# A change to a kernel

A Trainium2 kernel in raw Bass. Each change is traced through the code before it is run; then its result is given, and at the end why.

## The inputs

From the reference program:

~~~python
D_MODEL = 1024
BATCH = 1
SEQ = 1024
DEPTH = 2
DEC_BATCH = 1
DEC_SEQ = 64
PAST_LEN = 1024
CHUNK = 64
N_A = DEPTH // 2
N_B = DEPTH - N_A
N_DENSE = (DEPTH + 1) // 2
N_MOE = DEPTH // 2
HK = 8
HV = 16
DK = 128
DV = 128
QK_DIM = HK * DK
V_DIM = HV * DV
CONV_CH = 2 * QK_DIM + V_DIM
CONV_W = 4
A_PROJ = CONV_CH + V_DIM + 2 * HV
HQ = 16
HKV = 4
HD = 64
GQ = HQ // HKV
WINDOW = 128
ROT_DIM = HD // 4
ROPE_THETA = 500000.0
D_FF = 2816
N_EXPERTS = 8
TOP_K = 2
EPS = 1e-6
kernel_name = 'streaming_yoco_gdn_swa_moe_step'
_drawn_inputs = setup_inputs
def setup_inputs(seed: int = 0) -> dict:
    key = jax.random.key(seed)
    ks = jax.random.split(key, 32)
    f32 = jnp.float32
    nrm = lambda k, s, sc: jax.random.normal(k, s, f32) * sc
    win_c = min(WINDOW, PAST_LEN)
    dt = jnp.exp(jax.random.uniform(ks[10], (N_A, HV), f32, np.log(1e-3), np.log(1e-1)))
    return {
        'x_prompt': nrm(ks[0], (BATCH, SEQ, D_MODEL), 1.0),
        'x_sample': nrm(ks[1], (DEC_BATCH, DEC_SEQ, D_MODEL), 1.0),
        'cache_conv': nrm(ks[2], (N_A, DEC_BATCH, CONV_W - 1, CONV_CH), 1.0),
        'state_delta': nrm(ks[3], (N_A, DEC_BATCH, HV, DK, DV), DK ** -0.5),
        'cache_k': nrm(ks[4], (DEC_BATCH, win_c, HKV, HD), 1.0),
        'cache_v': nrm(ks[5], (DEC_BATCH, win_c, HKV, HD), 1.0),
        'norm_attn': 1.0 + nrm(ks[6], (DEPTH, D_MODEL), 0.05),
        'norm_ffn': 1.0 + nrm(ks[7], (DEPTH, D_MODEL), 0.05),
        'gdn_w_in': nrm(ks[8], (N_A, D_MODEL, A_PROJ), D_MODEL ** -0.5),
        'gdn_w_conv': nrm(ks[9], (N_A, CONV_W, CONV_CH), CONV_W ** -0.5),
        'gdn_a_log': jnp.log(jax.random.uniform(ks[11], (N_A, HV), f32, 1.0, 16.0)),
        'gdn_dt_bias': dt + jnp.log(-jnp.expm1(-dt)),
        'gdn_o_norm': 1.0 + nrm(ks[12], (N_A, DV), 0.05),
        'gdn_w_out': nrm(ks[13], (N_A, V_DIM, D_MODEL), V_DIM ** -0.5),
        'kv_norm': 1.0 + nrm(ks[14], (D_MODEL,), 0.05),
        'w_kv': nrm(ks[15], (D_MODEL, 2 * HKV * HD), D_MODEL ** -0.5),
        'swa_w_q': nrm(ks[16], (N_B, D_MODEL, HQ * HD), D_MODEL ** -0.5),
        'swa_sinks': nrm(ks[17], (N_B, HQ), 1.0),
        'swa_w_o': nrm(ks[18], (N_B, HQ * HD, D_MODEL), (HQ * HD) ** -0.5),
        'ffn_w1': nrm(ks[19], (N_DENSE, D_MODEL, D_FF), D_MODEL ** -0.5),
        'ffn_w3': nrm(ks[20], (N_DENSE, D_MODEL, D_FF), D_MODEL ** -0.5),
        'ffn_w2': nrm(ks[21], (N_DENSE, D_FF, D_MODEL), D_FF ** -0.5),
        'moe_router': nrm(ks[22], (N_MOE, D_MODEL, N_EXPERTS), D_MODEL ** -0.5),
        'moe_w1': nrm(ks[23], (N_MOE, N_EXPERTS, D_MODEL, D_FF), D_MODEL ** -0.5),
        'moe_w3': nrm(ks[24], (N_MOE, N_EXPERTS, D_MODEL, D_FF), D_MODEL ** -0.5),
        'moe_w2': nrm(ks[25], (N_MOE, N_EXPERTS, D_FF, D_MODEL), D_FF ** -0.5),
        'final_norm': 1.0 + nrm(ks[26], (D_MODEL,), 0.05),
    }
def setup_inputs(seed=0):
    import zlib
    import numpy as np
    out = dict(_drawn_inputs(seed))
    spreads = {}
    factors = {'swa_sinks': 8.0}
    for name, (base, spread) in spreads.items():
        noise = np.random.default_rng([zlib.crc32(name.encode()), seed]).standard_normal(out[name].shape)
        drawn = base * np.exp(spread * noise) if base else spread * noise
        out[name] = __import__('jax').numpy.asarray(drawn.astype(out[name].dtype))
    for name, factor in factors.items():
        out[name] = (out[name] * factor).astype(out[name].dtype)
    return out
~~~

## The kernel

This version passes the check below. Parts that the changes do not touch are left out, as marked.

~~~python
from contextlib import ExitStack
import numpy as np
import concourse.bass as bass
from concourse import mybir
F32 = mybir.dt.float32
I32 = mybir.dt.int32
U32 = mybir.dt.uint32
ACT = mybir.ActivationFunctionType
ALU = mybir.AluOpType
AX = mybir.AxisListType
P = 128
D = 1024
KD = D // P
PROMPT = 1024
SAMPLE = 64
TOK = PROMPT + SAMPLE
CHUNK = 64
TILES = [(s, min(P, TOK - s)) for s in range(0, TOK, P)]
NT = len(TILES)
BLK = [(0, 384), (384, 384), (768, 320)]
EPS = 1e-6
HK, HV, DK, DV = 8, 16, 128, 128
# ... lines 23 to 25 left out
CONV_W = 4
HIST = CONV_W - 1
PADW = HIST + PROMPT + HIST + SAMPLE
GROUPS = 4
GH = HV // GROUPS
GK = HK // GROUPS
HQ, HKV, HD = 16, 4, 64
WINDOW = 128
D_FF = 2816
KF = D_FF // P
NE = 8
# ... lines 37 to 44 stand in the diff
N_COL = 4
def constants():
    j, i = np.indices((P, P))
    same = j // CHUNK == i // CHUNK
    c = np.zeros((N_CONST, P, P), np.float32)
    c[C_ID] = j == i
    c[C_ONES] = 1
    c[C_INCL] = same & (j <= i)
    c[C_LAST] = same & (j % CHUNK == CHUNK - 1)
    r, f = j % HD, i % HD
# ... lines 55 to 60 stand in the diff
    tail[:, 0:NE] = NE - np.arange(NE)
    tail[:, NE] = np.arange(P)
    return np.concatenate([c.transpose(1, 0, 2).reshape(P, N_CONST * P), tail], axis=1)
def rope_tables():
    half = HD // 8
    inv = np.power(np.float32(500000.0), -np.arange(half, dtype=np.float32) * np.float32(2.0) / np.float32(2 * half))
    pos = np.concatenate([np.arange(PROMPT), 1024 + np.arange(SAMPLE)]).astype(np.float32)
    ang = (pos[:, None] * inv.astype(np.float32)[None, :]).astype(np.float32)
    t = np.zeros((2, P, TOK), np.float32)
    t[0] = 1
    for h in range(2):
# ... lines 72 to 75 left out
PRE = 1
class Stage:
# ... lines 78 to 82 left out
    def sb(self, name, shape, dt=F32):
        return self.stack.enter_context(self.nc.sbuf_tensor(f"{self.name}_{name}", shape, dt))
    def ps(self, name, shape, dt=F32):
        return self.stack.enter_context(self.nc.psum_tensor(f"{self.name}_{name}", shape, dt))
    def sem(self, name, pre=True):
        s = self.stack.enter_context(self.nc.semaphore(f"{self.name}_{name}"))
        self.sems.append(s)
        if pre:
            self.pre.append(s)
        return s
# ... lines 93 to 97 left out
    def __exit__(self, *exc):
        if exc[0] is None:
# ... lines 100 to 102 left out
class Chain:
    def __init__(self, eng, sem, base=0):
        self.eng, self.sem, self.base, self.n = eng, sem, base, 0
    def __call__(self, ins):
        self.n += 1
        ins.then_inc(self.sem, 1)
        self.eng.wait_ge(self.sem, PRE + self.base + self.n)
def hold(eng, passed):
    eng.sem_inc(passed, 1)
def load_stage(nc, m, io):
    with Stage(nc, "load") as st:
# ... lines 114 to 119 left out
        small, xl = st.sem("small_loaded"), [st.sem(f"frames_loaded{i}") for i in range(2)]
        turned, copied, gturn, mset = st.sem("tile_turned"), st.sem("tile_copied"), st.sem("gains_turned"), st.sem("eps_set")
        tiles_x = [io["x_prompt"][0, s:s + n, :] if s < PROMPT else io["x_sample"][0, :, :] for s, n in TILES]
        with st.block() as block:
# ... lines 124 to 140 left out
            def _(pe):
                pe.wait_ge(small, PRE + 16 * 11)
                ident = m["const"][:, 0:P]
# ... lines 144 to 200 left out
def gates_stage(nc, m, hT, io):
    NB = NT * HV
    with Stage(nc, "gates") as st:
# ... lines 204 to 212 left out
        cum, turned, emptied, stored, own = (st.sem(s) for s in ("cumulated", "turned", "emptied", "stored", "vector_own"))
        cst = lambda n: m["const"][:, n * P:(n + 1) * P]
# ... lines 215 to 273 left out
                dve.tensor_copy(m["cols"][:, :, :, K_GC], gc[:, :, :])
                dve.tensor_copy(m["cols"][:, :, :, K_BETA], beta[:, :, :])
                dve.wait_ge(av, PRE + 5)
                dve.scalar_tensor_tensor(out=m["cols"][:, :, :, K_NGB], in0=t0[:, :, :], scalar=-1.0, in1=beta[:, :, :], op0=ALU.mult, op1=ALU.mult)
# ... lines 278 to 282 left out
def project_stage(nc, m, hT, io, g):
    qk, vT, zT = m["qk"], m["vT"], m["zT"]
# ... lines 285 to 287 left out
    with Stage(nc, "proj") as st:
# ... lines 289 to 302 left out
        with st.block() as block:
# ... lines 304 to 339 left out
            def _(act):
                def empty(t):
                    act.wait_ge(done, PRE + t + 1)
                    if t < NC:
# ... lines 344 to 348 left out
                        act.activation(xpad[:, t % 2, PADW - SAMPLE:PADW], pm[:, t % 2, 2, 256:320], ACT.Copy).then_inc(emptied, 1)
                    else:
                        act.activation(zT[:, t - NC, 0:768].rearrange("p (b c) -> p b c", b=2), pm[:, t % 2, 0:2, 0:384], ACT.Silu)
                        act.activation(zT[:, t - NC, 768:TOK], pm[:, t % 2, 2, 0:320], ACT.Silu).then_inc(emptied, 1)
                def silu(i):
                    act.wait_ge(conved, PRE + i + 1)
                    act.activation(dest[i][:, 0:PROMPT], acc[:, i % 2, 0:PROMPT], ACT.Silu)
                    act.activation(dest[i][:, PROMPT:TOK], acc[:, i % 2, PROMPT + HIST:PADW - HIST], ACT.Silu).then_inc(silued, 1)
# ... lines 357 to 368 left out
            def _(dve):
                def unit(i):
                    dve.wait_ge(emptied, PRE + NM + i + 1)
                    v(dve.reciprocal(root[:, i % 2, 0:TOK], root[:, i % 2, 0:TOK]))
                    dve.scalar_tensor_tensor(out=qk[:, i, :], in0=qk[:, i, :], scalar=DK ** -0.5 if i < GK else 1.0, in1=root[:, i % 2, 0:TOK],
                                             op0=ALU.mult, op1=ALU.mult).then_inc(united, 1)
                v = Chain(dve, own)
                dve.tensor_copy(cw[:, :, 0:2], m["convw"][:, :, bass.ds(2 * g, 2)])
                dve.tensor_copy(cw[:, :, 2:4], m["convw"][:, :, bass.ds(2 * g + 8, 2)])
                v(dve.tensor_copy(cw[:, :, 4:8], m["convw"][:, :, bass.ds(4 * g + 16, 4)]))
                PW = PADW - HIST
                for i in range(NC):
# ... lines 381 to 384 left out
                    v(dve.tensor_scalar(acc[:, i % 2, 0:PW], xpad[:, i % 2, 0:PW], cw[:, 0, i:i + 1], None, ALU.mult))
                    for j in range(1, CONV_W):
                        op = dve.scalar_tensor_tensor(out=acc[:, i % 2, 0:PW], in0=xpad[:, i % 2, j:j + PW], scalar=cw[:, j, i:i + 1],
                                                      in1=acc[:, i % 2, 0:PW], op0=ALU.mult, op1=ALU.add)
                        if j < CONV_W - 1:
                            v(op)
                    op.then_inc(conved, 1)
                for i in range(4):
                    if i == 0:
                        dve.wait_ge(conved, PRE + NC)
                        dve.wait_ge(silued, PRE + NC)
                        dve.wait_ge(tails, PRE + NC)
                    if i >= 2:
                        dve.wait_ge(done, PRE + NM + i - 1)
                    dve.tensor_tensor(xpad[:, i % 2, 0:TOK], qk[:, i, :], qk[:, i, :], ALU.mult).then_inc(squared, 1)
# ... lines 400 to 432 stand in the diff
                sp.dma_start(S[:, 0, :, :], io["state_delta"][0, 0, bass.ds(GH * g, GH)].rearrange("h k v -> k h v")).then_inc(e["state_loaded"], 16)
                sp.wait_ge(e["s_new"], PRE + 2 * last_t + 1)
                sp.dma_start(io["delta_s"][0, 0, bass.ds(GH * g, GH)].rearrange("h k v -> k h v"), S[:, 1, :, :]).then_inc(e["last_stored"], 16)
# ... lines 436 to 609 stand in the diff
        w = st.sb("w", [P, GH, D])
        sq, root = st.sb("sq", [P, 2, TOK]), st.sb("root", [P, 2, TOK])
        pm = st.ps("pm", [P, 2, 3, 512])
        wl, squared, summed, rooted, inverted, normed, gated, added = (st.sem(s) for s in (
            "w_loaded", "squared", "summed", "rooted", "inverted", "normed", "gated", "added"))
        with st.block() as block:
            @block.sync
            def _(sp):
                sp.dma_start(w[:, :, :], io["gdn_w_out"][0][bass.ds(g * GH * DV, GH * DV), :].rearrange("(k p) c -> p k c", p=P)).then_inc(wl, 16)
            @block.gpsimd
            def _(pool):
                for h in range(GH):
                    if h >= 2:
                        pool.wait_ge(summed, PRE + h - 1)
                    pool.tensor_tensor(sq[:, h % 2, :], oT[:, h, :], oT[:, h, :], ALU.mult).then_inc(squared, 1)
            @block.tensor
            def _(pe):
                for h in range(GH):
# ... lines 628 to 630 left out
                    for b, (c, n) in enumerate(BLK):
                        last = pe.matmul(pm[:, h % 2, b, 0:n], m["const"][:, C_ONES * P:(C_ONES + 1) * P], sq[:, h % 2, c:c + n], start=True, stop=True)
# ... lines 633 to 644 left out
            def _(act):
                for h in range(GH):
# ... lines 647 to 649 left out
                    for b, (c, n) in enumerate(BLK):
                        last = act.activation(root[:, h % 2, c:c + n], pm[:, h % 2, b, 0:n], ACT.Sqrt, bias=m["eps"][:, :], scale=1.0 / DV)
                    last.then_inc(rooted, 1)
            @block.vector
            def _(dve):
                for h in range(GH):
# ... lines 656 to 658 left out
                    dve.scalar_tensor_tensor(out=oT[:, h, :], in0=oT[:, h, :], scalar=m["gains"][:, G_ONORM:G_ONORM + 1], in1=root[:, h % 2, :],
                                             op0=ALU.mult, op1=ALU.mult).then_inc(normed, 1)
                    dve.wait_ge(normed, PRE + h + 1)
                    dve.tensor_tensor(oT[:, h, :], oT[:, h, :], zT[:, h, :], ALU.mult).then_inc(gated, 1)
                for t in range(KD):
# ... lines 664 to 666 left out
                    dve.tensor_tensor(xT[:, t, 768:TOK], xT[:, t, 768:TOK], pm[:, t % 2, 2, 0:320], ALU.add).then_inc(added, 1)
def tails_stage(nc, m, io):
    with Stage(nc, "tails") as st:
        rows = st.sb("rows", [HIST * 32, 2, P])
        pt = st.ps("pt", [HIST * 32, 2, P])
        turned, copied, stored = st.sem("turned"), st.sem("copied"), st.sem("stored")
# ... lines 673 to 690 left out
def ffn_up_stage(nc, m, hT, hid, w1, w3):
    with Stage(nc, "ffnup") as st:
# ... lines 693 to 698 left out
        with st.block() as block:
# ... lines 700 to 718 left out
            def _(act):
                with act.Fori(0, KF) as f:
                    act.wait_ge(a_done, PRE + f + 1)
                    act.wait_ge(gated, PRE + f)
                    two, rest = blocks3(silu)
# ... lines 724 to 726 left out
            def _(dve):
                with dve.Fori(0, KF // 2) as i:
                    for u in range(2):
                        dve.wait_ge(used[u], PRE + i + 1)
                        dve.wait_ge(silued, PRE + 2 * i + u + 1)
                        two, rest = blocks3(hid[:, bass.ds(2 * i + u, 1), :].rearrange("p o t -> p (o t)"))
# ... lines 733 to 735 left out
def add_product_stage(nc, m, name, src, kt, load, parts=1):
    xT = m["xT"]
    with Stage(nc, name) as st:
# ... lines 739 to 743 left out
        with st.block() as block:
# ... lines 745 to 762 left out
            def _(dve):
                with dve.Fori(0, KD // 2) as i:
                    for u in range(2):
                        dve.wait_ge(done[u], PRE + i + 1)
                        two, rest = blocks3(xT[:, bass.ds(2 * i + u, 1), :].rearrange("p o t -> p (o t)"))
# ... lines 768 to 772 left out
KV_T = HKV * HD // P
VS = KEYS // CHUNK
def heads_stage(nc, m, name, hT, n_tiles, rotated, dests, loads, io):
    with Stage(nc, name) as st:
# ... lines 777 to 782 left out
        rope_l, done, copied, turned, rot, ready = (st.sem(s) for s in ("rope_loaded", "tile_summed", "tile_copied", "swapped", "rotate_step", "tile_ready"))
        with st.block() as block:
# ... lines 785 to 812 left out
            def _(act):
                for t in range(n_tiles):
# ... lines 815 to 817 left out
                    two, rest = blocks3(raw[:, t % 2, :])
# ... lines 819 to 821 left out
            def _(dve):
                dve.wait_ge(rope_l, PRE + 16)
                step = Chain(dve, rot)
                for t in range(n_tiles):
                    if t < rotated:
                        dve.wait_ge(turned, PRE + t + 1)
                        two, rest = blocks3(sn)
# ... lines 829 to 843 left out
def values_stage(nc, m, kT, vT, v128, io):
    with Stage(nc, "values") as st:
# ... lines 846 to 849 left out
        loaded, turned, copied, kturned, kcopied, stored = (st.sem(s) for s in ("loaded", "v_turned", "v_copied", "k_turned", "k_copied", "stored"))
        wins = [(s, (s - 2) * CHUNK, P) for s in range(2, 17)] + [(17, PROMPT - CHUNK, CHUNK), (VS - 1, PROMPT, SAMPLE)]
        ident = m["const"][:, 0:P]
# ... lines 853 to 893 left out
def attend_stage(nc, m, qT, kT, v128, aT):
    SPAN = WINDOW + CHUNK
    with Stage(nc, "attend") as st:
        qs, ks, vs = st.sb("qs", [P, 8, CHUNK]), st.sb("ks", [P, KV_T, SPAN]), st.sb("vs", [P, 2, HKV * HD])
# ... lines 898 to 902 left out
        ps = st.ps("scores", [P, HKV, 512])
        pt = st.ps("turned", [P, 2, 4, P])
# ... lines 905 to 908 left out
        passed = st.sem("passed")
        ident = m["const"][:, 0:P]
# ... lines 911 to 1040 left out
def route_stage(nc, m, hT, io, r):
    ramp, pidx = m["const"][:, N_CONST * P:N_CONST * P + NE], m["const"][:, N_CONST * P + NE:N_CONST * P + NE + 1]
    with Stage(nc, "route") as st:
        wr = st.sb("wr", [P, KD, NE])
        hrow = st.sb("hrow", [P, 2, D])
        lg, one, two, tmp, tmp2, offs, rank = (st.sb(n, [P, NT, NE]) for n in ("lg", "one", "two", "tmp", "tmp2", "offs", "rank"))
# ... lines 1047 to 1055 left out
        turned, h_copied = st.sem("turned"), st.sem("h_copied")
# ... lines 1057 to 1173 left out
def expert_stage(nc, m, io, r):
# ... lines 1175 to 1177 left out
    with Stage(nc, "experts") as st:
# ... lines 1179 to 1188 left out
        zero_set, tail_zeroed, passed = st.sem("zero_set"), st.sem("tail_zeroed"), st.sem("passed")
        one = lambda n: st.sem(n)
        two = lambda n: [st.sem(f"{n}{u}") for u in range(2)]
        ids_l, gathered = st.sem("ids_loaded", pre=False), st.sem("gathered", pre=False)
        turned, t_copied, y_stored = one("turned"), one("turn_copied"), one("y_stored")
# ... lines 1194 to 1202 left out
        with st.block() as block:
# ... lines 1204 to 1232 left out
            def _(pe):
                ident = m["const"][:, 0:P]
# ... lines 1235 to 1317 left out
def final_stage(nc, m, io, r):
    outs = [io["y_prompt"][0, s:s + n, :] if s < PROMPT else io["y_sample"][0, :, :] for s, n in TILES]
    with Stage(nc, "final") as st:
# ... lines 1321 to 1325 left out
        g_loaded, turned, mixed, step, squared, rooted, ready = (st.sem(n) for n in ("gain_loaded", "turned", "mixed", "vector_step", "squared", "rooted", "ready"))
# ... lines 1327 to 1377 left out
def moe_stages(nc, m, io):
# ... lines 1379 to 1381 left out
    with nc.sbuf_tensor("gate", [P, TOP_K, NT], F32) as gate, nc.sbuf_tensor("slot", [P, TOP_K, NT], U32) as slot, \
            nc.sbuf_tensor("jobs", [P, 16], I32) as jobs:
        r = {"gate": gate, "slot": slot, "jobs": jobs}
        with nc.sbuf_tensor("h_moe", [P, KD, TOK], F32) as hT:
# ... lines 1386 to 1424 left out
def build(nc, io):
    with ExitStack() as keep:
        sb = lambda name, shape, dt=F32: keep.enter_context(nc.sbuf_tensor(name, shape, dt))
        m = {"const": sb("const", [P, CONST_W]), "gains": sb("gains", [P, N_GAINS]), "convw": sb("convw", [P, CONV_W, 32]),
             "hist": sb("hist", [P, HIST, 32]), "tail": sb("tail", [P, 2, HIST, 32]), "eps": sb("eps", [P, 1]),
             "gdn_a_log": sb("a_log", [P, HV]), "gdn_dt_bias": sb("dt_bias", [P, HV]), "swa_sinks": sb("sinks", [P, HQ]),
             "xT": sb("xT", [P, KD, TOK])}
        m["rows_dram"] = nc.dram_tensor("decay_rows", (2, HV, TOK), F32).ap()
        load_stage(nc, m, io)
        with nc.sbuf_tensor("cols", [P, NT, HV, N_COL], F32) as cols, nc.sbuf_tensor("hT", [P, KD, TOK], F32) as hT:
# ... lines 1435 to 1437 left out
            with nc.Fori(0, GROUPS) as g, nc.sbuf_tensor("vT", [P, GH, TOK], F32) as vT, nc.sbuf_tensor("zT", [P, GH, TOK], F32) as zT:
                m["vT"], m["zT"] = vT, zT
                with nc.sbuf_tensor("qk", [P, 2 * GK, TOK], F32) as qk:
# ... lines 1441 to 1453 left out
    for n, shape in OUTPUTS:
# ... lines 1455 to 1458 left out
~~~

## The check

Each version is built for the chip and then run in the instruction-level simulator with its race detector on. The run must end, and the outputs must be finite and agree with the reference within bounds. A version can fail by a data race, a semaphore race, a deadlock, NaN or inf, wrong values, a read of memory that it has not written, or a refusal by the build. The simulator fills memory that was never written with NaN and refuses most reads of bytes that still belong to an earlier tile. The race detector takes semaphore waits and drains, with what follows from them, as order. Queue order serves between TensorE's matmuls and transposes, except in the row-tile case below; on another engine it does not order a compute instruction's write after an earlier compute instruction's read, whatever the distance. It also counts as data races, when nothing orders them, two engines on one PSUM bank and 32-partition quadrant, reads included; two matmuls from different row tiles of one tiling mode into one bank and quadrant; and two Pool instructions in which different Q7 cores both read or both write the same 16 partitions, the cores being counted from each operand's start partition. A wait on an engine's compute instruction covers its earlier compute instructions. Most reads of SBUF or PSUM bytes last written under another tensor's name are refused, padding included.

## Change 1, to the kernel above

~~~diff
--- before.py
+++ after.py
@@ -37,8 +37,8 @@
 G_ATTN0, G_ATTN1, G_FFN0, G_FFN1, G_KV, G_FINAL, G_ONORM = 0, 8, 16, 24, 32, 40, 48
 N_GAINS = 49
 LEVELS = (1, 2, 4, 8, 16, 32)
-C_ID, C_ONES, C_INCL, C_LAST, C_ROT, C_STRICT = 0, 1, 2, 3, 4, 5
-C_LVL = 6
+C_ID, C_ONES, C_INCL, C_LAST, C_ROT, C_STRICT, C_NID = 0, 1, 2, 3, 4, 5, 6
+C_LVL = 7
 N_CONST = C_LVL + len(LEVELS)
 CONST_W = N_CONST * P + 16
 K_GC, K_BETA, K_NGB, K_KDEC = 0, 1, 2, 3
@@ -55,6 +55,7 @@
     half = HD // 8
     c[C_ROT] = (j // HD == i // HD) * ((f < half) * (r == f + half) * -1.0 + ((f >= half) & (f < 2 * half)) * (r == f - half))
     c[C_STRICT] = j < i
+    c[C_NID] = j % CHUNK == i
     for n, s in enumerate(LEVELS):
         c[C_LVL + n] = (j // (2 * s) == i // (2 * s)) & (j % (2 * s) < s) & (i % (2 * s) >= s)
     tail = np.zeros((P, 16), np.float32)
@@ -400,33 +401,68 @@
                     if i >= 1:
                         unit(i - 1)
                 unit(3)
+ORDER = ("stage", "R0", "scores", "R1", "level0", "R2", "x1", "d1", "R3", "x2", "d2", "R4", "x3", "d3", "R5", "x4", "d4", "x5", "d5")
+def in_order(steps, rec, prep):
+    for what in ORDER:
+        if what[0] == "R":
+            c, part = divmod(int(what[1]), 3)
+            if rec is not None and c * CHUNK < rec[2]:
+                steps[f"R{part}"](rec[0], rec[1], c)
+        elif prep is not None:
+            t, par, n = prep
+            if what[0] in "xd":
+                steps[what[0]](t, par, n, int(what[1]))
+            else:
+                steps[what](t, par, n)
+def delta_tiles(eng, steps):
+    in_order(steps, None, (0, 0, P))
+    with eng.Fori(0, NT // 2 - 1) as i:
+        for u in range(2):
+            in_order(steps, (2 * i + u, u, P), (2 * i + u + 1, 1 - u, P))
+    in_order(steps, (NT - 3, 0, P), (NT - 2, 1, P))
+    in_order(steps, (NT - 2, 1, P), (NT - 1, 0, SAMPLE))
+    in_order(steps, (NT - 1, 0, SAMPLE), None)
 def delta_stage(nc, m, io, g):
     qk, vT = m["qk"], m["vT"]
     with Stage(nc, "delta") as st:
-        gcB, betaB = st.sb("gcB", [P, GH, TOK]), st.sb("betaB", [P, GH, TOK])
-        kst, qst, vst = st.sb("kst", [P, GK, P]), st.sb("qst", [P, GK, P]), st.sb("vst", [P, GH, P])
-        cst, egl = st.sb("cst", [P, GH, N_COL]), st.sb("egl", [P, GH, 2])
-        dec, attn, at, eg, qg, kd, vb, T, TT, Xs, rhs, vn = (st.sb(n, [P, GH, P]) for n in (
-            "dec", "attn", "at", "eg", "qg", "kd", "vb", "T", "TT", "Xs", "rhs", "vn"))
+        gb = st.sb("gb", [P, 2, 2, GH, P])
+        kst, qst, vst = st.sb("kst", [P, 2, GK, P]), st.sb("qst", [P, 2, GK, P]), st.sb("vst", [P, GH, P])
+        cst, egl = st.sb("cst", [P, 2, GH, N_COL]), st.sb("egl", [P, 2, GH, 2])
+        attn, qg, kd, vb, TT = (st.sb(n, [P, 2, GH, P]) for n in ("attn", "qg", "kd", "vb", "TT"))
+        dec, at, eg, X, rhs, vn = (st.sb(n, [P, GH, P]) for n in ("dec", "at", "eg", "X", "rhs", "vn"))
+        Tn, TTn, Xn = (st.sb(n, [P, GH, CHUNK]) for n in ("Tn", "TTn", "Xn"))
         BT = st.sb("BT", [P, 2, GH, P])
         S = st.sb("S", [P, 2, GH, DV])
-        b_turn = st.ps("turn", [P, 2, GH, P])
-        b_score, b_x, b_d, b_dt, b_ks, b_vn = (st.ps(n, [P, GH, P]) for n in ("score", "x", "d", "dt", "ks", "vnew"))
-        names = ("rows_loaded", "s_zeroed", "kq_staged", "v_staged", "cols_staged", "turned", "scored", "diffs", "dexp", "eg_ready",
+        b_vturn, b_score, b_x, b_ks, b_vn, b_s = (st.ps(n, [P, GH, P]) for n in ("vturn", "score", "x", "ks", "vnew", "supd"))
+        b_d = st.ps("d", [P, 2, GH, CHUNK])
+        b_o = st.ps("o", [P, 2, GH, CHUNK])
+        names = ("rows_loaded0", "rows_loaded1", "state_set", "kq_staged", "v_staged", "cols_staged", "turned", "scored", "diffs", "dexp", "eg_ready",
                  "masked", "at_half", "at_ready", "qg_ready", "kd_vb_ready", "lvl_masked", "x_summed", "x_copied", "deltas", "t_new",
                  "ks_summed", "rhs_ready", "vn_summed", "vn_copied", "o_summed", "s_summed", "o_copied", "s_new",
-                 "state_stored", "state_loaded", "last_stored")
+                 "state_stored", "state_loaded", "last_stored", "passed")
         e = {n: st.sem(n) for n in names}
-        passed = st.sem("passed")
         cst_sq = lambda n, r: m["const"][0:r, n * P:n * P + r]
-        over_heads = lambda a, r: a.unsqueeze(1).broadcast_to([r, GH, r])
+        over_heads = lambda a: a.unsqueeze(1).broadcast_to([a.shape[0], GH, a.shape[1]])
         L = len(LEVELS)
         last_t = NT - 1
+        quads = lambda n: [slice(r, r + CHUNK) for r in range(0, n, CHUNK)]
         with st.block() as block:
             @block.sync
             def _(sp):
-                for a, dst in ((0, gcB), (1, betaB)):
-                    sp.dma_start(dst[:, :, :], m["rows_dram"][a, bass.ds(GH * g, GH), :].unsqueeze(0).broadcast_to([P, GH, TOK])).then_inc(e["rows_loaded"], 16)
+                def load(t, par, n):
+                    for a in range(2):
+                        sp.dma_start(gb[:, par, a, :, 0:n], m["rows_dram"][a, bass.ds(GH * g, GH), bass.ds(t * P, n)].unsqueeze(0)
+                                     .broadcast_to([P, GH, n])).then_inc(e[f"rows_loaded{par}"], 16)
+                def next_load(t, par, n):
+                    sp.wait_ge(e["at_ready"], PRE + t - 1)
+                    sp.wait_ge(e["eg_ready"], PRE + t - 1)
+                    load(t, par, n)
+                load(0, 0, P)
+                load(1, 1, P)
+                with sp.Fori(1, NT // 2) as i:
+                    for u in range(2):
+                        next_load(2 * i + u, u, P)
+                next_load(last_t, 0, SAMPLE)
                 sp.wait_ge(e["s_new"], PRE + 2 * last_t)
                 sp.dma_start(io["delta_p"][0, 0, bass.ds(GH * g, GH)].rearrange("h k v -> k h v"), S[:, 0, :, :]).then_inc(e["state_stored"], 16)
                 sp.wait_ge(e["state_stored"], PRE + 16)
@@ -436,174 +472,196 @@
                 sp.wait_ge(e["last_stored"], PRE + 16)
             @block.gpsimd
             def _(pool):
-                def tile(t, n):
-                    pool.wait_ge(e["s_summed"], PRE + 2 * t)
+                def stage(t, par, n):
+                    pool.wait_ge(e["turned"], PRE + t)
                     pool.tensor_copy(vst[:, :, 0:n], vT[:, :, bass.ds(t * P, n)]).then_inc(e["v_staged"], 1)
-                    pool.tensor_copy(cst[:, :, :], m["cols"][:, bass.ds(t, 1), bass.ds(GH * g, GH), :].rearrange("p o h c -> p (o h) c")).then_inc(e["cols_staged"], 1)
-                    pool.wait_ge(e["at_ready"], PRE + t + 1)
-                    for l in range(L):
-                        if l >= 2:
-                            pool.wait_ge(e["t_new"], PRE + t * L + l - 1)
-                        pool.tensor_tensor(BT[0:n, l % 2, :, 0:n], at[0:n, :, 0:n], over_heads(cst_sq(C_LVL + l, n), n), ALU.mult).then_inc(e["lvl_masked"], 1)
-                pool.memset(S[:, 0, :, :], 0.0).then_inc(e["s_zeroed"], 1)
-                with pool.Fori(0, last_t) as t:
-                    tile(t, P)
-                tile(last_t, SAMPLE)
+                    if not (isinstance(t, int) and t == 0):
+                        pool.wait_ge(e["s_summed"], PRE + 2 * (t - 1))
+                    pool.tensor_copy(cst[:, par, :, :], m["cols"][:, bass.ds(t, 1), bass.ds(GH * g, GH), :].rearrange("p o h c -> p (o h) c")).then_inc(e["cols_staged"], 1)
+                def masks(t, par, n, l):
+                    if l == 0:
+                        pool.wait_ge(e["at_ready"], PRE + t + 1)
+                    else:
+                        pool.wait_ge(e["t_new"], PRE + t * L + l - 1)
+                    pool.tensor_tensor(BT[0:n, l % 2, :, 0:n], at[0:n, :, 0:n], over_heads(cst_sq(C_LVL + l, n)), ALU.mult).then_inc(e["lvl_masked"], 1)
+                def level0(t, par, n):
+                    masks(t, par, n, 0)
+                    masks(t, par, n, 1)
+                def x(t, par, n, l):
+                    if l + 1 < L:
+                        masks(t, par, n, l + 1)
+                skip = lambda *a: None
+                pool.memset(S[:, 0, :, :], 0.0)
+                pool.memset(X[:, :, :], 0.0).then_inc(e["state_set"], 1)
+                delta_tiles(pool, {"stage": stage, "scores": skip, "level0": level0, "x": x, "d": skip, "R0": skip, "R1": skip, "R2": skip})
             @block.tensor
             def _(pe):
-                def k_state(t, c, r):
+                ident = m["const"][:, 0:P]
+                def stage(t, par, n):
+                    pe.wait_ge(e["kq_staged"], PRE + t + 1)
+                    pe.wait_ge(e["v_staged"], PRE + t + 1)
+                    pe.wait_ge(e["x_copied"], PRE + (L - 1) * t)
+                    pe.wait_ge(e["kd_vb_ready"], PRE + t)
+                    pe.wait_ge(e["at_ready"], PRE + t)
+                    for k in range(GK):
+                        pe.transpose(b_x[0:n, k, :], kst[:, par, k, 0:n], ident)
+                    for h in range(GH):
+                        last = pe.transpose(b_vturn[0:n, h, :], vst[:, h, 0:n], ident)
+                    last.then_inc(e["turned"], 1)
+                    for k in range(GK):
+                        pe.matmul(b_score[0:n, k, 0:n], kst[:, par, k, 0:n], kst[:, par, k, 0:n], start=True, stop=True)
+                    for k in range(GK):
+                        last = pe.matmul(b_score[0:n, GK + k, 0:n], kst[:, par, k, 0:n], qst[:, par, k, 0:n], start=True, stop=True)
+                    last.then_inc(e["scored"], 1)
+                def level0(t, par, n):
+                    pe.wait_ge(e["kd_vb_ready"], PRE + t + 1)
+                    pe.wait_ge(e["lvl_masked"], PRE + t * L + 1)
+                    for h in range(GH):
+                        last = pe.matmul(b_x[0:n, h, 0:CHUNK], BT[0:n, 0, h, 0:n], m["const"][0:n, C_NID * P:C_NID * P + CHUNK], start=True, stop=True)
+                    last.then_inc(e["x_summed"], 1)
+                def x(t, par, n, l):
+                    pe.wait_ge(e["lvl_masked"], PRE + t * L + l + 1)
+                    pe.wait_ge(e["t_new"], PRE + t * L + l)
+                    for h in range(GH):
+                        last = pe.matmul(b_x[0:n, h, 0:CHUNK], BT[0:n, l % 2, h, 0:n], Tn[0:n, h, :], start=True, stop=True)
+                    last.then_inc(e["x_summed"], 1)
+                def d(t, par, n, l):
+                    pe.wait_ge(e["x_copied"], PRE + t * (L - 1) + l)
+                    for h in range(GH):
+                        if l < L - 1:
+                            pe.matmul(b_d[0:n, 0, h, :], TT[0:n, par, h, 0:n], Xn[0:n, h, :], start=True, stop=True)
+                        last = pe.matmul(b_d[0:n, 1, h, :], X[0:n, h, 0:n], TTn[0:n, h, :], start=True, stop=True)
+                    last.then_inc(e["deltas"], 1)
+                def k_state(t, par, c):
+                    r = c * CHUNK
+                    if isinstance(t, int) and t == last_t:
+                        pe.wait_ge(e["state_loaded"], PRE + 16)
                     pe.wait_ge(e["s_new"], PRE + 2 * t + c)
                     pe.wait_ge(e["rhs_ready"], PRE + 2 * t + c)
                     for h in range(GH):
-                        last = pe.matmul(b_ks[r:r + CHUNK, h, :], kst[:, h // 2, r:r + CHUNK], S[:, c, h, :], start=True, stop=True)
+                        last = pe.matmul(b_ks[r:r + CHUNK, h, :], kst[:, par, h // 2, r:r + CHUNK], S[:, c, h, :], start=True, stop=True)
                     last.then_inc(e["ks_summed"], 1)
-                def tile(t, n, sample=False):
-                    ident = m["const"][:, 0:P]
-                    pe.wait_ge(e["kq_staged"], PRE + t + 1)
-                    pe.wait_ge(e["v_staged"], PRE + t + 1)
-                    pe.wait_ge(e["o_copied"], PRE + 2 * t)
-                    pe.wait_ge(e["s_new"], PRE + 2 * t)
-                    for k in range(GK):
-                        pe.transpose(b_turn[0:n, 0, k, :], kst[:, k, 0:n], ident)
+                def v_new(t, par, c):
+                    r = c * CHUNK
+                    pe.wait_ge(e["t_new"], PRE + (t + 1) * L)
+                    pe.wait_ge(e["vn_copied"], PRE + 2 * t + c)
+                    pe.wait_ge(e["rhs_ready"], PRE + 2 * t + c + 1)
+                    hold(pe, e["passed"])
                     for h in range(GH):
-                        last = pe.transpose(b_turn[0:n, 1, h, :], vst[:, h, 0:n], ident)
-                    last.then_inc(e["turned"], 1)
-                    pe.wait_ge(e["at_ready"], PRE + t)
-                    for k in range(GK):
-                        pe.matmul(b_score[0:n, k, 0:n], kst[:, k, 0:n], kst[:, k, 0:n], start=True, stop=True)
-                    for k in range(GK):
-                        last = pe.matmul(b_score[0:n, GK + k, 0:n], kst[:, k, 0:n], qst[:, k, 0:n], start=True, stop=True)
-                    last.then_inc(e["scored"], 1)
-                    if sample:
-                        pe.wait_ge(e["state_loaded"], PRE + 16)
-                    k_state(t, 0, 0)
-                    for l in range(L):
-                        pe.wait_ge(e["lvl_masked"], PRE + t * L + l + 1)
-                        pe.wait_ge(e["t_new"], PRE + t * L + l)
-                        for h in range(GH):
-                            last = pe.matmul(b_x[0:n, h, 0:n], BT[0:n, l % 2, h, 0:n], T[0:n, h, 0:n] if l else ident[0:n, 0:n], start=True, stop=True)
-                        last.then_inc(e["x_summed"], 1)
-                        if l:
-                            pe.wait_ge(e["x_copied"], PRE + t * (L - 1) + l)
-                            for h in range(GH):
-                                if l < L - 1:
-                                    pe.matmul(b_d[0:n, h, 0:n], TT[0:n, h, 0:n], Xs[0:n, h, 0:n], start=True, stop=True)
-                                last = pe.matmul(b_dt[0:n, h, 0:n], Xs[0:n, h, 0:n], TT[0:n, h, 0:n], start=True, stop=True)
-                            last.then_inc(e["deltas"], 1)
-                    for c in range(n // CHUNK):
-                        r = c * CHUNK
-                        if c:
-                            k_state(t, c, r)
-                        pe.wait_ge(e["rhs_ready"], PRE + 2 * t + c + 1)
-                        pe.wait_ge(e["t_new"], PRE + (t + 1) * L)
-                        pe.wait_ge(e["vn_copied"], PRE + 2 * t + c)
-                        hold(pe, passed)
-                        for h in range(GH):
-                            last = pe.matmul(b_vn[r:r + CHUNK, h, :], TT[r:r + CHUNK, h, r:r + CHUNK], rhs[r:r + CHUNK, h, :], start=True, stop=True)
-                        last.then_inc(e["vn_summed"], 1)
-                        pe.wait_ge(e["kd_vb_ready"], PRE + t + 1)
-                        pe.wait_ge(e["qg_ready"], PRE + t + 1)
-                        pe.wait_ge(e["o_copied"], PRE + 2 * t + c)
-                        pe.wait_ge(e["vn_copied"], PRE + 2 * t + c + 1)
-                        for h in range(GH):
-                            pe.matmul(b_turn[:, 0, h, 0:CHUNK], S[:, c, h, :], qg[:, h, r:r + CHUNK], start=True, stop=False)
-                            last = pe.matmul(b_turn[:, 0, h, 0:CHUNK], vn[r:r + CHUNK, h, :], attn[r:r + CHUNK, h, r:r + CHUNK], start=False, stop=True)
-                        last.then_inc(e["o_summed"], 1)
-                        for h in range(GH):
-                            last = pe.matmul(b_turn[:, 1, h, :], kd[r:r + CHUNK, h, :], vn[r:r + CHUNK, h, :], start=True, stop=True)
-                        last.then_inc(e["s_summed"], 1)
-                pe.wait_ge(e["s_zeroed"], PRE + 1)
-                with pe.Fori(0, last_t) as t:
-                    tile(t, P)
-                tile(last_t, SAMPLE, sample=True)
+                        last = pe.matmul(b_vn[r:r + CHUNK, h, :], TT[r:r + CHUNK, par, h, r:r + CHUNK], rhs[r:r + CHUNK, h, :], start=True, stop=True)
+                    last.then_inc(e["vn_summed"], 1)
+                def out_and_state(t, par, c):
+                    r = c * CHUNK
+                    pe.wait_ge(e["qg_ready"], PRE + t + 1)
+                    pe.wait_ge(e["o_copied"], PRE + 2 * t + c)
+                    pe.wait_ge(e["vn_copied"], PRE + 2 * t + c + 1)
+                    for h in range(GH):
+                        last = pe.matmul(b_s[:, h, :], kd[r:r + CHUNK, par, h, :], vn[r:r + CHUNK, h, :], start=True, stop=True)
+                    last.then_inc(e["s_summed"], 1)
+                    for h in range(GH):
+                        pe.matmul(b_o[:, 0, h, :], S[:, c, h, :], qg[:, par, h, r:r + CHUNK], start=True, stop=False)
+                        last = pe.matmul(b_o[:, 0, h, :], vn[r:r + CHUNK, h, :], attn[r:r + CHUNK, par, h, r:r + CHUNK], start=False, stop=True)
+                    last.then_inc(e["o_summed"], 1)
+                pe.wait_ge(e["state_set"], PRE + 1)
+                delta_tiles(pe, {"stage": stage, "scores": lambda *a: None, "level0": level0, "x": x, "d": d, "R0": k_state, "R1": v_new, "R2": out_and_state})
             @block.scalar
             def _(act):
-                def tile(t, n):
-                    act.wait_ge(e["s_summed"], PRE + 2 * t)
-                    act.activation(kst[:, :, 0:n], qk[:, GK:2 * GK, bass.ds(t * P, n)], ACT.Copy)
-                    act.activation(qst[:, :, 0:n], qk[:, 0:GK, bass.ds(t * P, n)], ACT.Copy).then_inc(e["kq_staged"], 1)
-                    act.wait_ge(e["s_new"], PRE + 2 * t)
+                def stage(t, par, n):
+                    if not (isinstance(t, int) and t == 0):
+                        act.wait_ge(e["o_summed"], PRE + 2 * (t - 1))
+                        act.wait_ge(e["s_new"], PRE + 2 * (t - 1))
+                    act.activation(kst[:, par, :, 0:n], qk[:, GK:2 * GK, bass.ds(t * P, n)], ACT.Copy)
+                    act.activation(qst[:, par, :, 0:n], qk[:, 0:GK, bass.ds(t * P, n)], ACT.Copy).then_inc(e["kq_staged"], 1)
+                    act.wait_ge(e[f"rows_loaded{par}"], PRE + 16 * t + 32 - 16 * par)
                     for c in range(n // CHUNK):
-                        act.activation(egl[:, :, c:c + 1], gcB[:, :, bass.ds(t * P + (c + 1) * CHUNK - 1, 1)], ACT.Exp)
-                    act.activation(eg[:, :, 0:n], gcB[:, :, bass.ds(t * P, n)], ACT.Exp).then_inc(e["eg_ready"], 1)
+                        act.activation(egl[:, par, :, c:c + 1], gb[:, par, 0, :, (c + 1) * CHUNK - 1:(c + 1) * CHUNK], ACT.Exp)
+                    act.wait_ge(e["qg_ready"], PRE + t)
+                    act.activation(eg[:, :, 0:n], gb[:, par, 0, :, 0:n], ACT.Exp).then_inc(e["eg_ready"], 1)
+                def scores(t, par, n):
                     act.wait_ge(e["diffs"], PRE + t + 1)
                     act.activation(dec[0:n, :, 0:n], dec[0:n, :, 0:n], ACT.Exp).then_inc(e["dexp"], 1)
                     act.wait_ge(e["turned"], PRE + t + 1)
                     act.wait_ge(e["cols_staged"], PRE + t + 1)
                     for h in range(GH):
-                        act.activation(kd[0:n, h, :], b_turn[0:n, 0, h // 2, :], ACT.Copy, scale=cst[0:n, h, K_KDEC:K_KDEC + 1])
+                        act.activation(kd[0:n, par, h, :], b_x[0:n, h // 2, :], ACT.Copy, scale=cst[0:n, par, h, K_KDEC:K_KDEC + 1])
                     for h in range(GH):
-                        last = act.activation(vb[0:n, h, :], b_turn[0:n, 1, h, :], ACT.Copy, scale=cst[0:n, h, K_BETA:K_BETA + 1])
+                        last = act.activation(vb[0:n, par, h, :], b_vturn[0:n, h, :], ACT.Copy, scale=cst[0:n, par, h, K_BETA:K_BETA + 1])
                     last.then_inc(e["kd_vb_ready"], 1)
-                    for l in range(1, L):
-                        act.wait_ge(e["x_summed"], PRE + t * L + l + 1)
-                        act.activation(Xs[0:n, :, 0:n], b_x[0:n, :, 0:n], ACT.Copy).then_inc(e["x_copied"], 1)
-                    for c in range(n // CHUNK):
-                        r = c * CHUNK
-                        act.wait_ge(e["vn_summed"], PRE + 2 * t + c + 1)
-                        act.activation(vn[r:r + CHUNK, :, :], b_vn[r:r + CHUNK, :, :], ACT.Copy).then_inc(e["vn_copied"], 1)
-                        act.wait_ge(e["o_summed"], PRE + 2 * t + c + 1)
-                        act.activation(vT[:, :, bass.ds(t * P + r, CHUNK)], b_turn[:, 0, :, 0:CHUNK], ACT.Copy).then_inc(e["o_copied"], 1)
-                act.wait_ge(e["rows_loaded"], PRE + 32)
-                with act.Fori(0, last_t) as t:
-                    tile(t, P)
-                tile(last_t, SAMPLE)
+                def x(t, par, n, l):
+                    act.wait_ge(e["x_summed"], PRE + t * L + l + 1)
+                    act.activation(Xn[0:n, :, :], b_x[0:n, :, 0:CHUNK], ACT.Copy)
+                    for q in quads(n):
+                        last = act.activation(X[q, :, q], b_x[q, :, 0:CHUNK], ACT.Copy)
+                    last.then_inc(e["x_copied"], 1)
+                def v_copy(t, par, c):
+                    r = c * CHUNK
+                    act.wait_ge(e["vn_summed"], PRE + 2 * t + c + 1)
+                    act.activation(vn[r:r + CHUNK, :, :], b_vn[r:r + CHUNK, :, :], ACT.Copy).then_inc(e["vn_copied"], 1)
+                def o_copy(t, par, c):
+                    act.wait_ge(e["o_summed"], PRE + 2 * t + c + 1)
+                    act.activation(vT[:, :, bass.ds(t * P + c * CHUNK, CHUNK)], b_o[:, 0, :, :], ACT.Copy).then_inc(e["o_copied"], 1)
+                skip = lambda *a: None
+                act.wait_ge(e["state_set"], PRE + 1)
+                delta_tiles(act, {"stage": stage, "scores": scores, "level0": skip, "x": x, "d": skip, "R0": skip, "R1": v_copy, "R2": o_copy})
             @block.vector
             def _(dve):
-                def right_side(t, c):
+                def stage(t, par, n):
+                    dve.wait_ge(e["cols_staged"], PRE + t + 1)
+                    dve.wait_ge(e[f"rows_loaded{par}"], PRE + 16 * t + 32 - 16 * par)
+                    for h in range(GH):
+                        last = dve.tensor_scalar(dec[0:n, h, 0:n], gb[0:n, par, 0, h, 0:n], cst[0:n, par, h, K_GC:K_GC + 1], 0.0, ALU.subtract, ALU.min)
+                    last.then_inc(e["diffs"], 1)
+                def scores(t, par, n):
+                    dve.wait_ge(e["dexp"], PRE + t + 1)
+                    dve.tensor_tensor(dec[0:n, :, 0:n], dec[0:n, :, 0:n], over_heads(cst_sq(C_INCL, n)), ALU.mult).then_inc(e["masked"], 1)
+                    dve.wait_ge(e["lvl_masked"], PRE + L * t)
+                    dve.wait_ge(e["masked"], PRE + t + 1)
+                    dve.wait_ge(e["scored"], PRE + t + 1)
+                    pairs = lambda a: a[0:n, :, 0:n].rearrange("p (k two) c -> p k two c", two=2)
+                    score = lambda k: b_score[0:n, k:k + GK, 0:n].unsqueeze(2).broadcast_to([n, GK, 2, n])
+                    dve.tensor_tensor(pairs(at), score(0), pairs(dec), ALU.mult).then_inc(e["at_half"], 1)
+                    if not (isinstance(t, int) and t == 0):
+                        dve.wait_ge(e["o_summed"], PRE + 2 * (t - 1))
+                    dve.tensor_tensor(pairs(attn[:, par]), score(GK), pairs(dec), ALU.mult)
+                    dve.wait_ge(e["at_half"], PRE + t + 1)
+                    dve.tensor_tensor(at[0:n, :, 0:n], at[0:n, :, 0:n], gb[0:n, par, 1, :, 0:n], ALU.mult).then_inc(e["at_ready"], 1)
+                    dve.wait_ge(e["eg_ready"], PRE + t + 1)
+                    twice = lambda a: a.rearrange("p (k two) c -> p k two c", two=2)
+                    dve.tensor_tensor(twice(qg[:, par, :, 0:n]), qst[:, par, :, 0:n].unsqueeze(2).broadcast_to([P, GK, 2, n]), twice(eg[:, :, 0:n]), ALU.mult).then_inc(e["qg_ready"], 1)
+                def level0(t, par, n):
+                    dve.wait_ge(e["lvl_masked"], PRE + t * L + 1)
+                    dve.tensor_tensor(TT[0:n, par, :, 0:n], over_heads(cst_sq(C_ID, n)), BT[0:n, 0, :, 0:n], ALU.subtract)
+                    for q in quads(n):
+                        dve.tensor_tensor(TTn[q, :, :], over_heads(m["const"][q, C_NID * P:C_NID * P + CHUNK]), BT[q, 0, :, q], ALU.subtract)
+                    dve.wait_ge(e["x_summed"], PRE + t * L + 1)
+                    dve.tensor_tensor(Tn[0:n, :, :], over_heads(m["const"][0:n, C_NID * P:C_NID * P + CHUNK]), b_x[0:n, :, 0:CHUNK], ALU.subtract).then_inc(e["t_new"], 1)
+                def d(t, par, n, l):
+                    dve.wait_ge(e["t_new"], PRE + t * L + l)
+                    dve.wait_ge(e["deltas"], PRE + t * (L - 1) + l)
+                    if l < L - 1:
+                        dve.tensor_tensor(Tn[0:n, :, :], Tn[0:n, :, :], b_d[0:n, 0, :, :], ALU.subtract)
+                    for q in quads(n):
+                        last = dve.tensor_tensor(TT[q, par, :, q], TTn[q, :, :], b_d[q, 1, :, :], ALU.subtract)
+                    if l < L - 1:
+                        last = dve.tensor_tensor(TTn[0:n, :, :], TTn[0:n, :, :], b_d[0:n, 1, :, :], ALU.subtract)
+                    last.then_inc(e["t_new"], 1)
+                def right_side(t, par, c):
                     r = c * CHUNK
+                    if c == 0:
+                        dve.wait_ge(e["kd_vb_ready"], PRE + t + 1)
                     dve.wait_ge(e["ks_summed"], PRE + 2 * t + c + 1)
                     for h in range(GH):
-                        last = dve.scalar_tensor_tensor(out=rhs[r:r + CHUNK, h, :], in0=b_ks[r:r + CHUNK, h, :], scalar=cst[r:r + CHUNK, h, K_NGB:K_NGB + 1],
-                                                        in1=vb[r:r + CHUNK, h, :], op0=ALU.mult, op1=ALU.add)
+                        last = dve.scalar_tensor_tensor(out=rhs[r:r + CHUNK, h, :], in0=b_ks[r:r + CHUNK, h, :], scalar=cst[r:r + CHUNK, par, h, K_NGB:K_NGB + 1],
+                                                        in1=vb[r:r + CHUNK, par, h, :], op0=ALU.mult, op1=ALU.add)
                     last.then_inc(e["rhs_ready"], 1)
-                def tile(t, n):
-                    ident = over_heads(cst_sq(C_ID, n), n)
-                    dve.wait_ge(e["cols_staged"], PRE + t + 1)
+                def new_state(t, par, c):
+                    dve.wait_ge(e["s_summed"], PRE + 2 * t + c + 1)
                     for h in range(GH):
-                        last = dve.tensor_scalar(dec[0:n, h, 0:n], gcB[0:n, h, bass.ds(t * P, n)], cst[0:n, h, K_GC:K_GC + 1], 0.0, ALU.subtract, ALU.min)
-                    last.then_inc(e["diffs"], 1)
-                    dve.wait_ge(e["dexp"], PRE + t + 1)
-                    dve.tensor_tensor(dec[0:n, :, 0:n], dec[0:n, :, 0:n], over_heads(cst_sq(C_INCL, n), n), ALU.mult).then_inc(e["masked"], 1)
-                    dve.wait_ge(e["masked"], PRE + t + 1)
-                    dve.wait_ge(e["scored"], PRE + t + 1)
-                    for h in range(GH):
-                        last = dve.tensor_tensor(at[0:n, h, 0:n], b_score[0:n, h // 2, 0:n], dec[0:n, h, 0:n], ALU.mult)
-                    last.then_inc(e["at_half"], 1)
-                    for h in range(GH):
-                        dve.tensor_tensor(attn[0:n, h, 0:n], b_score[0:n, GK + h // 2, 0:n], dec[0:n, h, 0:n], ALU.mult)
-                    dve.wait_ge(e["at_half"], PRE + t + 1)
-                    dve.tensor_tensor(at[0:n, :, 0:n], at[0:n, :, 0:n], betaB[0:n, :, bass.ds(t * P, n)], ALU.mult).then_inc(e["at_ready"], 1)
-                    dve.wait_ge(e["eg_ready"], PRE + t + 1)
-                    for h in range(GH):
-                        last = dve.tensor_tensor(qg[:, h, 0:n], qst[:, h // 2, 0:n], eg[:, h, 0:n], ALU.mult)
-                    last.then_inc(e["qg_ready"], 1)
-                    dve.wait_ge(e["kd_vb_ready"], PRE + t + 1)
-                    right_side(t, 0)
-                    dve.wait_ge(e["lvl_masked"], PRE + t * L + 1)
-                    dve.tensor_tensor(TT[0:n, :, 0:n], ident, BT[0:n, 0, :, 0:n], ALU.subtract)
-                    dve.wait_ge(e["x_summed"], PRE + t * L + 1)
-                    dve.tensor_tensor(T[0:n, :, 0:n], ident, b_x[0:n, :, 0:n], ALU.subtract).then_inc(e["t_new"], 1)
-                    dve.wait_ge(e["t_new"], PRE + t * L + 1)
-                    for l in range(1, L):
-                        dve.wait_ge(e["deltas"], PRE + t * (L - 1) + l)
-                        if l < L - 1:
-                            dve.tensor_tensor(T[0:n, :, 0:n], T[0:n, :, 0:n], b_d[0:n, :, 0:n], ALU.subtract)
-                        dve.tensor_tensor(TT[0:n, :, 0:n], TT[0:n, :, 0:n], b_dt[0:n, :, 0:n], ALU.subtract).then_inc(e["t_new"], 1)
-                        if l < L - 1:
-                            dve.wait_ge(e["t_new"], PRE + t * L + l + 1)
-                    for c in range(n // CHUNK):
-                        if c:
-                            right_side(t, c)
-                        dve.wait_ge(e["s_summed"], PRE + 2 * t + c + 1)
-                        for h in range(GH):
-                            last = dve.scalar_tensor_tensor(out=S[:, 1 - c, h, :], in0=S[:, c, h, :], scalar=egl[:, h, c:c + 1], in1=b_turn[:, 1, h, :],
-                                                            op0=ALU.mult, op1=ALU.add)
-                        last.then_inc(e["s_new"], 1)
-                dve.wait_ge(e["rows_loaded"], PRE + 32)
-                with dve.Fori(0, last_t) as t:
-                    tile(t, P)
-                tile(last_t, SAMPLE)
+                        last = dve.scalar_tensor_tensor(out=S[:, 1 - c, h, :], in0=S[:, c, h, :], scalar=egl[:, par, h, c:c + 1], in1=b_s[:, h, :],
+                                                        op0=ALU.mult, op1=ALU.add)
+                    last.then_inc(e["s_new"], 1)
+                skip = lambda *a: None
+                delta_tiles(dve, {"stage": stage, "scores": scores, "level0": level0, "x": skip, "d": d, "R0": right_side, "R1": skip, "R2": new_state})
 def mix_out_stage(nc, m, io, g):
     oT, zT, xT = m["vT"], m["zT"], m["xT"]
     with Stage(nc, "mixout") as st:
~~~

### Trace

1. Hunks in order.
 - Constants: `C_NID = 6` is inserted and `C_LVL` becomes 7. `const` grows by 128 fp32 per partition.
 - `c[C_NID] = j % CHUNK == i` adds a packed identity, non-zero only in columns 0..63.
 - `ORDER`, `in_order` and `delta_tiles` are new: recurrence of tile t is interleaved with preparation of tile t+1.
 - Allocations: `gb` replaces `gcB` and `betaB`; `kst, qst, cst, egl, attn, qg, kd, vb, TT` are doubled; `X` is full and `Tn, TTn, Xn` are packed. PSUM is now six [P,4,128] tensors plus `b_d` and `b_o`.
 - SP: two rows loads per tile on `rows_loaded0/1`.
 - Pool: staging, masks, two memsets. PE, ACT and DVE: bodies split into steps.

2. Do the tiles and PSUM add up? The six tensors are 4*128*4 = 2048 bytes each, and `b_d` and `b_o` are 2*4*64*4 = 2048 each, making 8 banks exactly. The loop `Fori(0, 3)` gives rec/prep pairs 0/1, 1/2, ... 5/6. Then come 6/7, 7/8 and rec 8. Tile 8 has n=64, so `c * CHUNK < rec[2]` drops R3..R5. Every tile is prepared once and used once. In the stage itself two 17408-byte buffers become one 8192-byte buffer; the doubled tiles add less than is freed. The persistent `const` growth is 512 bytes, and the totals of other stages cannot be formed.

3. Can a row load overwrite `gb` early, or a wait be met by the wrong loads? The wait is `16 * t + 32 - 16 * par`: t=0 gives 32, t=1 par 1 gives 32, t=2 gives 64, t=7 par 1 gives 128, t=8 gives 160 (five pairs). SP's `Fori(1, 4)` loads 2..7, then 8. The load for t waits `at_ready` and `eg_ready` at t-1, hence tile t-2 has finished its DVE and ACT reads of that half. Those reads followed the full count of the previous pair, so no two pairs of one parity are in flight. This closes.

4. Do the staging steps form a cycle? Pool stage(t) needs `turned` at t and `s_summed` at 2(t-1). ACT stage(t) needs `o_summed` and `s_new` at 2(t-1) and `qg_ready` at t. PE stage(t) needs current staging plus previous-tile counts. For tile 1 ACT's counts are 0, 0 and 1, and PE's are 5 for `x_copied` and 1 each for `kd_vb_ready` and `at_ready`, all produced during tile 0's preparation. R0 of tile 0 needs `s_new` at 0; DVE's R0 needs `ks_summed` 1, which PE issues in its R0. PE's R1 needs `t_new` at 6, already produced by d5 of tile 0, and `rhs_ready` 1. For tile 8 `state_loaded` follows `s_new` 16, met by tile 7's R5. Each wait points earlier in `ORDER`; no cycle.

5. Is the packed algebra right? `BT` is block diagonal, because every level mask keeps j and i in one 64-block. `BT^T @ Tn` therefore gives rows of each block in 64 packed columns. Level 0 uses the C_NID columns, giving packed `BT^T`; `Tn` subtracts that from C_NID. For the transposed side `X` must be full, and its off-diagonal blocks come from `pool.memset(X[:, :, :], 0.0)`. ACT and PE wait `state_set` before touching it, and ACT writes only `X[q, :, q]`. Off-diagonal `TT` blocks are set by level 0 to zero and left alone. Values close.

6. Can Pool overwrite a mask in use? masks(t,1) waits `t_new` at 6t, after x5 of the previous tile read slot 1. masks(t,0) waits `at_ready` t+1, which DVE raises after d5 of t-1, hence after PE's `deltas` behind x4. In x1, slot 0 is overwritten by level 2 after `t_new` at 6t+1, whose increment sits on the `Tn` operation behind DVE's two kinds of `BT` read. All closed. Pool operands start at partition 0, so the core mapping stays the same.

7. Are PSUM banks kept apart? `b_x` holds the k transposes until `kd_vb_ready`, which level0 waits. x(l) waits `t_new` 6t+l, which lies behind the earlier copy. `b_d` is rewritten only after `x_copied` of a level that itself waited for the previous `t_new`. `b_s` is protected by `s_new` in `k_state`, `b_o` by `o_copied`, `b_vn` by `vn_copied`, and `b_ks` by `rhs_ready`. Closed.

8. Now DVE's own buffers. `dec` is written in stage(t) after scores(t-1) read it. Between them DVE waited `lvl_masked` in level0, which follows `at_ready`, which covers those reads. Closed. `S[:, 1 - c]` was read by DVE one chunk earlier; `s_summed` follows PE's wait on that `s_new`. Closed.

9. `TTn` in d(0, 0, 128, 1): DVE waits `t_new` at 1 and `deltas` at 1. It then issues:
 - `Tn` in place.
 - `TT[q, par, :, q], TTn[q, :, :], b_d[q, 1, :, :]` for q = 0..63, reading `TTn` rows 0..63.
 - the same for q = 64..127, reading rows 64..127.
 - `dve.tensor_tensor(TTn[0:n, :, :], TTn[0:n, :, :], b_d[0:n, 1, :, :], ALU.subtract)`, writing all 128 rows of `TTn`.
 Does anything order the last write after the two separate reads? The waits stand only at the top of `d`, before all four. The reads carry no increment, since `last` is replaced and `then_inc(e["t_new"], 1)` sits on the write alone. No drain stands between. The check says queue order outside TensorE does not order a compute instruction's write after an earlier compute instruction's read, whatever the distance. The Trainium skill (VectorE page) also warns that the per-op DRAIN is a start-to-start gap and not a visibility fence; it promises no ordering here. The access pair overlaps in bytes and is unordered.

10. Could a later wait rescue it? The `t_new` wait of the next d lies after the write, so it orders later work only. The old body had `T` and `TT` each updated in place by one instruction, with no second reader. The suspicion stands for levels 1 to 4; level 5 skips the write.

11. Operand legality: the pair views have partition plus three free dims. DVE takes one PSUM input with one SBUF input. The two-SBUF-input subtractions of level0 start both in partition 0 or both in 64. Nothing found to refuse.

12. Ranking: the unordered `TTn` read and write is met in the first tile's d1, on every schedule. Nothing printed before it deadlocks, reads unwritten bytes or breaks a build rule. The numbers would probably come out right in queue order, but the race detector should report a data race on `TTn` in the vector engine.

Verdict before the run: it fails with a data race (chance of passing: 10 in 100).

### Result

The version failed with a data race.

~~~text
RaceCondition: Single-core race (core 0)
WRITE(delta_TTn) without proper synchronization with prior op READ(delta_TTn) which is DVE instruction #116, but this WRITE is only synchronized with DVE instructions through #114.
Prior Instruction I-2902 : DVE TensorTensor out=[dt.float32@delta_TT_set:[[1024, 64], [128, 4], [1, 64]]] in=[dt.float32@delta_TTn_set:[[256, 64], [1, 256]], dt.float32@delta_d_set+256:[[512, 64], [1, 256]]] op=AluOpType.subtract 
Current Instruction I-2904 : DVE TensorTensor out=[dt.float32@delta_TTn_set:[[256, 128], [1, 256]]] in=[dt.float32@delta_TTn_set:[[256, 128], [1, 256]], dt.float32@delta_d_set+256:[[512, 128], [1, 256]]] op=AluOpType.subtract  update:S[delta_t_new]++1
~~~

## Trying a fix

Step 9 found it. I-2902 is the subtraction reading `TTn` rows 0..63, DVE #116; I-2904 is the 128-row write in place. The waits on top of `d` cover DVE through #114 only, so a wait on the second read must stand before the write.

~~~diff
--- before.py
+++ after.py
@@ -440,5 +440,5 @@
                  "masked", "at_half", "at_ready", "qg_ready", "kd_vb_ready", "lvl_masked", "x_summed", "x_copied", "deltas", "t_new",
                  "ks_summed", "rhs_ready", "vn_summed", "vn_copied", "o_summed", "s_summed", "o_copied", "s_new",
-                 "state_stored", "state_loaded", "last_stored", "passed")
+                 "state_stored", "state_loaded", "last_stored", "passed", "ttn_read")
         e = {n: st.sem(n) for n in names}
         cst_sq = lambda n, r: m["const"][0:r, n * P:n * P + r]
@@ -644,4 +644,6 @@
                         last = dve.tensor_tensor(TT[q, par, :, q], TTn[q, :, :], b_d[q, 1, :, :], ALU.subtract)
                     if l < L - 1:
+                        last.then_inc(e["ttn_read"], 1)
+                        dve.wait_ge(e["ttn_read"], PRE + t * (L - 2) + l)
                         last = dve.tensor_tensor(TTn[0:n, :, :], TTn[0:n, :, :], b_d[0:n, 1, :, :], ALU.subtract)
                     last.then_inc(e["t_new"], 1)
~~~

The last quadrant read now raises `ttn_read`, and a wait on it covers both reads before `TTn` is written. Levels 1 to 4 give four counts per tile, which `t * (L - 2) + l` matches, the 64-row tile included. Each later increment follows the wait in DVE order. New risks are one more semaphore and a fault hidden behind the first; `dec`, `at`, `BT` and the PSUM banks were traced again and nothing was found. Chance of passing: 83 in 100.

The patched version passed the check.

The pass confirms that waiting on `ttn_read` closes the reported hazard and that the other counts hold in the simulator; the patched version was not run on a chip. It cures the fault: the wait covers both reads, and the interleaving and packed tiles stay. The `TTn` write now waits until these reads, and the `Tn` subtraction before them, are complete. The `Tn` subtraction could stand between the increment and the wait, which no run tested.

## Why change 1 failed

The deciding rule is the check's: outside TensorE, queue order does not order a compute instruction's write after an earlier compute instruction's read on the same engine. Before the change, `T` and `TT` were each updated in place by one instruction, with no separate DVE reader. Harm on a chip is unclear: the VectorE page measures stale reads after a write and denies that the DRAIN is a visibility fence, but the case here is a write after a read.

The trace in hindsight. Step 9 decided it, and step 10 rightly limits the pattern to levels 1 to 4. Step 4's "Each wait points earlier in `ORDER`" is too strong: DVE's `d` waits for `deltas` from PE's `d` of the same step, and DVE's `scores` for `dexp` from ACT's `scores`. There is still no cycle. Recounted: eight PSUM banks, row waits 32, 64, 128 and 160, `x_copied` 5 for tile 1, and `s_new` 16 before the sample state. The race result settles only the `TTn` doubt. The pass of the patched version shows that, in the simulator, the interleaved order, the packed algebra and the space all hold. Step 12's remark that the numbers would probably come out right was not tested on the unpatched code, since the race ended that run.

To carry over. When a compute instruction on any engine but TensorE overwrites bytes that an earlier compute instruction on the same engine reads, as when an in-place update is split, check that a semaphore wait or a drain, or what follows from one, orders the write after every such read, or that the new value goes to another slot. A wait on the last of the reads covers the earlier ones.
